# A change to a kernel

A Trainium2 kernel in Tile. Each change is traced through the code before it is run; then its result is given, and at the end why.

## The inputs

From the reference program:

~~~python
D_MODEL = 1024
BATCH = 1
SEQ = 1024
DEPTH = 2
N_MEM = 256
D_MAIN = D_MODEL
N_POOL_GROUPS = 4
POOL_WINDOWS = (2, 4, 8, 16)
POOL_GROUP = D_MAIN // N_POOL_GROUPS
FOX_HEADS = 16
FOX_HEAD_DIM = D_MAIN // FOX_HEADS
MEM_HEADS = 4
MEM_HEAD_DIM = 128
D_MEM = MEM_HEADS * MEM_HEAD_DIM
D_MIX = D_MAIN + D_MEM
D_IN = 2 * D_MIX
N_A = DEPTH // 2
N_B = DEPTH - N_A
Q_BLOCK = 128
ALPHA = (2 * DEPTH) ** 0.25
BETA = (8 * DEPTH) ** -0.25
LN_EPS = 1e-5
DEPTH_2 = 1
MIX_WIDTH = D_MODEL
GMLP_WIDTH = MIX_WIDTH // 2
RWKV_WIDTH = MIX_WIDTH - GMLP_WIDTH
HEAD_DIM = 64
GMLP_HEADS = GMLP_WIDTH // HEAD_DIM
RWKV_HEADS = RWKV_WIDTH // HEAD_DIM
CHUNK = 128
DECAY_LORA = 32
ICLR_LORA = 32
GATE_LORA = 96
RWKV_PROJ = 3 * RWKV_WIDTH + DECAY_LORA + ICLR_LORA + GATE_LORA
IN_WIDTH = 2 * GMLP_WIDTH + RWKV_PROJ
N_GROUPS = 4
EXPERTS_PER_GROUP = 8
N_EXPERTS = N_GROUPS * EXPERTS_PER_GROUP
TOP_K = 2
EXPERT_HIDDEN = 512
MOE_BLOCK = 128
RMS_EPS = 1e-6
GN_EPS = 64e-5
def setup_inputs(seed=0):
    out = dict(first_inputs(seed))
    for name, value in second_inputs(seed + 1).items():
        if name != "x":
            out[name + "_2"] = value
    return out
def setup_inputs(seed=0):
    import zlib
    import numpy as np
    out = dict(_drawn_inputs(seed))
    spreads = {}
    factors = {'mem': 2.888,
     'w_mem_kv': 2.747,
     'pool_scale': 3.359,
     'ada_b_2': 4.137,
     'norm1_g_2': 3.245,
     'gmlp_ln_w_2': 8.0,
     'gmlp_ln_b_2': 8.0,
     'gmlp_bs_2': 3.234,
     'rwkv_w2_2': 8.0,
     'rwkv_k_k_2': 21.809,
     'rwkv_k_a_2': 4.827,
     'rwkv_gn_w_2': 8.0,
     'rwkv_gn_b_2': 39.903,
     'norm2_g_2': 3.248,
     'router_group_b_2': 8.0,
     'router_expert_b_2': 25.15}
    for name, (base, spread) in spreads.items():
        noise = np.random.default_rng([zlib.crc32(name.encode()), seed]).standard_normal(out[name].shape)
        drawn = base * np.exp(spread * noise) if base else spread * noise
        out[name] = __import__('jax').numpy.asarray(drawn.astype(out[name].dtype))
    for name, factor in factors.items():
        out[name] = (out[name] * factor).astype(out[name].dtype)
    return out
~~~

## The kernel

This version passes the check below. Parts that the changes do not touch are left out, as marked.

~~~python
from contextlib import ExitStack
import numpy as np
import concourse.bass as bass
import concourse.tile as tile
from concourse import mybir
F32 = mybir.dt.float32
F32R = mybir.dt.float32r
BF16 = mybir.dt.bfloat16
I32 = mybir.dt.int32
AF = mybir.ActivationFunctionType
ALU = mybir.AluOpType
AX = mybir.AxisListType
PSUM = bass.MemoryType.PSUM
DRAM = bass.MemoryType.DRAM
S = 1024
D = 1024
NT = S // 128
KD = D // 128
ALPHA = 4.0 ** 0.25
# ... lines 20 to 24 left out
MEM_H = 4
NM = 256
N_EXP = 32
class Prog:
    def __init__(self, tc, ins, out):
# ... lines 30 to 33 left out
        self.items = []
        self.open = {}
    def pool(self, name, bufs=1, space=None, right=False):
        st = ExitStack()
        kw = {"reuse_waits": "tile", "side": "right" if right else "left"} if space is None else {"space": space}
        p = st.enter_context(self.tc.tile_pool(name=name, bufs=bufs, **kw))
        self.open[name] = st
        return p
    def close(self, *names):
        for n in names:
# ... lines 44 to 57 stand in the diff
        raws, hl = {}, {}
        def load():
            nonlocal loaded
            ap, cols, eng = specs[loaded][:3]
            t = self.raw.tile([128, 1024], F32, name="raw", tag="raw")
            self.nc.sync.dma_start(t[:ap.shape[0], :cols], ap)
            raws[loaded] = t
            loaded += 1
        def split_one():
            nonlocal split
            while loaded <= split:
                load()
            ap, cols, eng, *scale = specs[split]
            r = raws.pop(split)[:, :cols]
            if scale:
                row = scale[0]()
                rv = r.rearrange("p (k n) -> p k n", n=512)
                self.nc.gpsimd.tensor_tensor(rv, rv, row.unsqueeze(1).to_broadcast([128, cols // 512, 512]), ALU.mult)
            h = self.hl.tile([128, 1024], F32R, name="wh", tag="wh")[:, :cols]
            l = self.hl.tile([128, 1024], F32R, name="wl", tag="wl")[:, :cols]
            p = ap.shape[0]
            self.nc.scalar.copy(h[:p], r[:p])
            e = self.nc.gpsimd if eng == "g" else self.nc.vector
            e.tensor_tensor(l[:p], r[:p], h[:p].bitcast(F32), ALU.subtract)
# ... lines 82 to 90 stand in the diff
                    split_one()
                args = [hl.pop(used + j) for j in range(k)]
                used += k
                while split < want:
                    split_one()
                while loaded < min(n, split + self.raw_bufs):
                    load()
                fn(*args)
            else:
                fn()
        self.items = []
    def mm3(self, ps, ah, al, bh, bl, start, stop):
        mm = self.nc.tensor.matmul
        mm(ps, ah, bh, start=start, stop=False)
        mm(ps, ah, bl, start=False, stop=False)
        mm(ps, al, bh, start=False, stop=stop)
    def split(self, h, l, src, eng="v"):
        self.nc.scalar.copy(h, src)
        e = self.nc.gpsimd if eng == "g" else self.nc.vector
        e.tensor_tensor(l, src, h.bitcast(F32), ALU.subtract)
    def bank(self):
        return self.ps1.tile([128, 512], F32, name="mm", tag="mm")
    def banks2(self):
        return self.ps2.tile([128, 1024], F32, name="at", tag="at")
    def weave(self, dense, side, per=1):
        k = 0
        for d, (fn, specs) in enumerate(dense):
            self.add(fn, *specs)
            c = 0
            while k < len(side) and side[k][0] <= d and c < per:
# ... lines 121 to 125 left out
    def setup(self):
# ... lines 127 to 133 left out
        self.raw = self.pool("raw", self.raw_bufs)
        self.hl = self.pool("hl", self.hl_bufs)
        self.small = self.pool("small", 4)
        self.ps1 = self.pool("ps1", 2, PSUM)
# ... lines 138 to 147 left out
        self.dram = self.pool("dram", 1, DRAM)
        self.x1d = self.dram.tile([S, D], F32, name="x1d")
        self.x2d = self.dram.tile([S, D], F32, name="x2d")
    def open_xt(self):
        if "xt" not in self.open:
            self.xt = self.pool("xt", 1)
        self.xh = [self.xt.tile([128, KD, 512], F32R, name=f"xh{h}", tag=f"xh{h}") for h in range(2)]
        self.xl = [self.xt.tile([128, KD, 512], F32R, name=f"xl{h}", tag=f"xl{h}") for h in range(2)]
    def load_xt(self, src, j):
        if j == 0:
            self.open_xt()
        h, j = divmod(j, 4)
        t = self.ld.tile([128, 1024], F32, name="ld", tag="ld", bufs=2)
        tv = t.rearrange("p (k n) -> p k n", k=2)
        self.nc.sync.dma_start(tv, src[:, 2 * j:2 * j + 2, h * 512:(h + 1) * 512])
        self.split(self.xh[h][:, 2 * j:2 * j + 2], self.xl[h][:, 2 * j:2 * j + 2], tv)
    def proj(self, spec, evac, M=128):
        hold = {}
        def half(h):
            wh, wl = hold["w"]
            ps = self.bank()[:M]
            for k in range(KD):
                self.mm3(ps, wh[:, k], wl[:, k], self.xh[h][:, k], self.xl[h][:, k], k == 0, k == KD - 1)
            evac(h, ps)
        def first(w):
# ... lines 173 to 188 stand in the diff
                t = mt.tile([128, 1024], F32, name="ld", tag="ld", bufs=2)
# ... lines 190 to 204 stand in the diff
                for j in range(2):
                    k = 2 * c + j
                    s = slice(m * 128, (m + 1) * 128)
                    self.mm3(hold["ps"][m], self.memh[:, k, s], self.meml[:, k, s], wh[:, j], wl[:, j],
# ... lines 209 to 224 stand in the diff
        q, sg, P, PT = {}, {}, {}, {}
        def begin():
            self.mp = self.pool("mp", right=True)
            self.ymem = []
        def q_evac(hd):
            def f(h, ps):
                qh = self.mp.tile([128, 512], F32R, name="qh", tag="qh", bufs=3)
                ql = self.mp.tile([128, 512], F32R, name="ql", tag="ql", bufs=3)
                self.split(qh, ql, ps)
                q[hd, h] = (qh, ql)
            return f
        def g_evac(hd):
            def f(h, ps):
                sg[hd, h] = self.silu2(self.mp, ps, 3)
            return f
        def logits(u):
            hd, h = u
            qh, ql = q.pop(u)
            ps = self.banks2().rearrange("p (t m) -> p t m", t=4)
            for t in range(4):
                s = slice(t * 128, (t + 1) * 128)
                self.mm3(ps[:, t], qh[:, s], ql[:, s], self.mkh[:, hd], self.mkl[:, hd], True, True)
            st = self.small.tile([128, 16], F32, name="mst", tag="mst")
            nc.vector.reduce_max(st[:, 0:4], ps, axis=AX.X)
            nc.vector.tensor_scalar(st[:, 4:8], st[:, 0:4], -scale, None, ALU.mult)
            p = self.mp.tile([128, 4, NM], F32, name="P", tag="P", bufs=2)
            for t in range(4):
                nc.scalar.activation(p[:, t], ps[:, t], AF.Exp, bias=st[:, 4 + t:5 + t], scale=scale,
                                     accum_out=st[:, 8 + t:9 + t])
            nc.vector.reciprocal(st[:, 12:16], st[:, 8:12])
            for t in range(4):
                nc.vector.tensor_scalar(p[:, t], p[:, t], st[:, 12 + t:13 + t], None, ALU.mult)
            P[u] = p
        def turn(u):
            p = P.pop(u)
            ps = self.banks2().rearrange("p (m s) -> p m s", m=2)
            for m in range(2):
                for t in range(4):
                    nc.tensor.transpose(ps[:, m, t * 128:(t + 1) * 128], p[:, t, m * 128:(m + 1) * 128], self.ident)
            th = self.mp.tile([128, 2, 512], F32R, name="PTh", tag="PTh")
            tl = self.mp.tile([128, 2, 512], F32R, name="PTl", tag="PTl")
            self.split(th, tl, ps)
            PT[u] = (th, tl)
        def values(u):
            hd, h = u
            th, tl = PT.pop(u)
            ps = self.bank()
            for m in range(2):
                s = slice(hd * 128, (hd + 1) * 128)
                self.mm3(ps, self.mvh[:, m, s], self.mvl[:, m, s], th[:, m], tl[:, m], m == 0, m == 1)
            if h == 0:
                self.ymem.append(self.y_tile())
# ... lines 277 to 279 left out
        for hd in range(MEM_H):
            dense += self.proj((self.i["w_in"][l, 8 + hd], 1024, "g"), q_evac(hd))
            dense += self.proj((self.i["w_in"][l, 20 + hd], 1024, "g"), g_evac(hd))
        units = [(hd, h) for hd in range(MEM_H) for h in range(2)]
        side = []
        for n in range(len(units) + 2):
            fs = []
            if n < len(units):
                fs.append(lambda u=units[n]: logits(u))
            if 0 <= n - 1 < len(units):
                fs.append(lambda u=units[n - 1]: turn(u))
            if 0 <= n - 2 < len(units):
                fs.append(lambda u=units[n - 2]: values(u))
            hd, h = units[min(n, len(units) - 1)]
            side.append((4 * hd + 2 * h + 1, lambda fs=fs: [f() for f in fs]))
# ... lines 295 to 298 left out
        nc.scalar.activation(sg, ps, AF.Tanh, scale=0.5)
        nc.vector.scalar_tensor_tensor(sg, sg, 1.0, ps, op0=ALU.add, op1=ALU.mult)
        return sg
    def y_tile(self):
        return (self.yp.tile([128, 1024], F32R, name="yh", tag="yh"),
                self.yp.tile([128, 1024], F32R, name="yl", tag="yl"))
    def y_out(self, pool, y, h, ps, scale, sg):
        t = pool.tile([128, 512], F32, name="y32", tag="y32", bufs=1)
        self.nc.vector.scalar_tensor_tensor(t, ps, scale, sg, op0=ALU.mult, op1=ALU.mult)
        c = slice(h * 512, (h + 1) * 512)
# ... lines 309 to 342 stand in the diff
        return t
    def rsqrt(self, out, x, tmp):
        self.nc.gpsimd.tensor_tensor(out, x, self.nhalf[:, 0:1], ALU.pow)
    def layer_norm(self, i, gt, bt):
        nc = self.nc
        r = self.r[i]
# ... lines 349 to 356 left out
    def turn_rows(self, i, src):
        nc = self.nc
        h, o = divmod(i, 4)
        s = slice(o * 128, (o + 1) * 128)
        ps = self.banks2().rearrange("p (k t) -> p k t", k=KD)
        for k in range(KD):
            nc.tensor.transpose(ps[:, k], src[:, k * 128:(k + 1) * 128], self.ident)
        self.split(self.xh[h][:, :, s], self.xl[h][:, :, s], ps)
# ... lines 365 to 371 stand in the diff
            self.close("mp", "kv")
            rp = self.pool("r", right=True)
            self.r = [rp.tile([128, 1024], F32, name=f"r{i}") for i in range(NT)]
            for i in range(NT):
                nc.sync.dma_start(self.r[i], self.i["x"][i * 128:(i + 1) * 128])
            self.pg = self.pool("pg", right=True)
# ... lines 378 to 387 left out
        def u_evac(g, j):
            w = W[g]
            def f(h, ps):
# ... lines 391 to 402 left out
                while sh < w:
# ... lines 404 to 413 left out
                    PM[g, h] = [pg.tile([128, 2, 512], F32R, name=f"pm{a}", tag=f"pm{a}{h}", bufs=1) for a in "hl"]
                self.split(PM[g, h][0][:, j], PM[g, h][1][:, j], pm, "g")
            return f
        def g_evac(g, j):
            def f(h, ps):
                SG[g, j, h] = self.silu2(self.pg, ps, 4)
            return f
        def mix(g, w):
            wh, wl = [t.rearrange("p (k n) -> p k n", k=2) for t in w]
            for j in range(2):
                self.ymain[2 * g + j] = self.y_tile()
            for h in range(2):
                for j in range(2):
                    y = self.ymain[2 * g + j]
                    ph, pl = PM[g, h]
                    ps = self.bank()
                    s = slice(j * 128, (j + 1) * 128)
                    for k in range(2):
                        self.mm3(ps, wh[:, k, s], wl[:, k, s], ph[:, k], pl[:, k], k == 0, k == 1)
                    c = 2 * g + j
                    self.y_out(self.pg, y, h, ps, self.psc[:, c:c + 1], SG.pop((g, j, h)))
        def ug(g):
            it = []
            for j in range(2):
                it += self.proj((self.i["w_in"][0, 2 * g + j], 1024, "g"), u_evac(g, j))
            for j in range(2):
                it += self.proj((self.i["w_in"][0, 12 + 2 * g + j], 1024, "g"), g_evac(g, j))
            return it
# ... lines 442 to 444 left out
        L = u[0] + self.out_group("w_out", 0, 0, ymem, True) + [mixitem(0)] + u[1] + [mixitem(1)] + u[2][:2]
        L += self.out_group("w_out", 0, 1, lambda: [self.ymain[k] for k in range(4)], False)
        L += u[2][2:] + [mixitem(2)] + u[3] + [mixitem(3)]
        for it in L:
            self.add(it[0], *it[1])
        def end_pool():
            self.close("pg")
            self.lnp = self.pool("ln", right=True)
            self.gt = self.row(self.lnp, self.i["ln_g"][0], "gt")
            self.bt = self.row(self.lnp, self.i["ln_b"][0], "bt")
            self.open_xt()
        self.add(end_pool)
        done = []
        def last(i):
# ... lines 459 to 470 stand in the diff
        dt = self.dram.tile
        self.qd = dt([8, 2, 128, S], F32, name="qd")
        self.kd = dt([8, 2, 128, S], F32, name="kd")
        self.vd = dt([NT, 128, FOX_H, 128], F32, name="vd")
# ... lines 475 to 481 stand in the diff
            self.close("mp", "kv")
            self.st = self.pool("st", right=True)
        self.add(begin)
        hold = {}
        def qk_evac(dst, p, scale):
            def f(h, ps):
                if h == 0:
                    hold["t"] = [self.st.tile([128, S], F32R, name=f"qk{a}", tag=f"qk{a}", bufs=2) for a in "hl"]
                th, tl = hold["t"]
                c = slice(h * 512, (h + 1) * 512)
                nc.scalar.activation(th[:, c], ps, AF.Copy, scale=scale)
                nc.vector.scalar_tensor_tensor(tl[:, c], ps, scale, th[:, c].bitcast(F32), op0=ALU.mult, op1=ALU.subtract)
                if h == 1:
                    nc.sync.dma_start(dst[p, 0], th.bitcast(F32))
                    nc.sync.dma_start(dst[p, 1], tl.bitcast(F32))
            return f
        def g_evac(p):
            def f(h, ps):
                sg = self.silu2(self.st, ps, 2)
                nc.sync.dma_start(self.gd[p][:, h * 512:(h + 1) * 512], sg)
            return f
        def f_evac(h, ps):
            st = self.st
            if h == 0:
                self.fb = st.tile([16, 1], F32, name="fb")
                nc.sync.dma_start(self.fb, self.i["b_forget"])
                hold["f"] = st.tile([16, S], F32, name="fe")
                hold["c"] = [st.tile([16, 512 + S], F32, name=f"c{a}", tag=f"c{a}") for a in range(2)]
                for c in hold["c"]:
                    nc.gpsimd.memset(c[:, :512], 0.0)
            nc.scalar.activation(hold["c"][0][:, 512 + h * 512:1024 + h * 512], ps, AF.Identity, bias=self.fb)
        def f_tail():
            x, m, e = [c[:, 512:] for c in hold["c"]] + [hold["f"]]
# ... lines 515 to 518 left out
        def f_scan():
            x, m, e = [c[:, 512:] for c in hold["c"]] + [hold["f"]]
            a, b = hold["c"]
            nc.gpsimd.tensor_tensor(a[:, 512:], m, e, ALU.subtract)
            sh = 1
            while sh < S:
# ... lines 525 to 528 left out
        def v_group(g):
            hold = {}
            def quantum(i):
                h, o = divmod(i, 4)
                s = slice(o * 128, (o + 1) * 128)
                ps = self.bank()[:, :256]
                for k in range(KD):
                    wh, wl = hold["w"][k // 4]
                    self.mm3(ps, self.xh[h][:, k, s], self.xl[h][:, k, s], wh[:, k % 4], wl[:, k % 4],
                             k == 0, k == KD - 1)
                v = self.st.tile([128, 4, 2, 64], F32R, name="vst", tag="vst", bufs=3)
                self.split(v[:, :, 0], v[:, :, 1], ps.rearrange("p (a b) -> p a b", a=4))
                nc.sync.dma_start(self.vd[i][:, 4 * g:4 * g + 4], v.rearrange("p a b c -> p a (b c)").bitcast(F32))
            def start(w0, w1):
                hold["w"] = [[t.rearrange("p (k n) -> p k n", k=4) for t in w] for w in (w0, w1)]
                quantum(0)
            it = [(start, [(self.i["w_v"][g, c], 1024, "g") for c in range(2)])]
            return it + [(lambda i=i: quantum(i), []) for i in range(1, NT)]
        dense = self.proj((self.i["w_f"], KD * 16, "g"), f_evac, M=16)
# ... lines 548 to 561 left out
        def mod_unit(n, j):
# ... lines 563 to 573 left out
            for a in range(2):
                k = 2 * j + a
                s = self.cc[:, k:k + 1]
                if k == 0:
                    hold["acc"] = st.tile([128, 512], F32, name="acc", tag="acc", bufs=2)
                    nc.vector.tensor_scalar(hold["acc"], t[:, a], s, None, ALU.mult)
                else:
                    nc.vector.scalar_tensor_tensor(hold["acc"], t[:, a], s, hold["acc"], op0=ALU.mult, op1=ALU.add)
            mod_load(m + 3)
            if j == 3:
                hold["accs"] = hold.get("accs", []) + [(n, hold["acc"])]
        def mod_sum():
            n, acc = hold["accs"].pop(0)
            ps = self.bank()[:1]
# ... lines 588 to 593 left out
        for m in range(49):
            side.append((4 + m, lambda m=m: mod_unit(*divmod(m, 4))))
            if m and m % 4 == 0:
                side.append((6 + m, mod_sum))
        side.sort(key=lambda t: t[0])
        self.weave(dense, side, 2)
        self.add(lambda: self.close("st", "xt"))
    def layer1_fox(self):
        nc = self.nc
        A, B, C, V, NCB, G = {}, {}, {}, {}, {}, {}
        P, PT, O, L, T, X = {}, {}, {}, {}, {}, {}
        self.ymain = {}
        def begin():
            rp = self.pool("r", right=True)
# ... lines 608 to 620 left out
        def load_head(hd):
            p, e = divmod(hd, 2)
            s = slice(64 * e, 64 * e + 64)
# ... lines 624 to 640 left out
        def qk(u):
# ... lines 642 to 644 left out
            qs = slice(i * 128, n)
# ... lines 646 to 670 left out
        def turn(u):
            hd, i = u
            p, _ = P.pop(u)
            ps = self.banks2().rearrange("p (k t) -> p k t", t=128)
            for k in range(i + 1):
                nc.tensor.transpose(ps[:, k], p[:, k * 128:(k + 1) * 128], self.ident)
            if i % 2 == 0:
                t = {}
                for a in "hl":
                    t[a, 0] = self.fx.tile([128, 4, 256], F32R, name=f"pt{a}0", tag=f"pt{a}0", bufs=2)
                    if i >= 4:
                        t[a, 1] = self.fx.tile([128, 4, 256], F32R, name=f"pt{a}1", tag=f"pt{a}1", bufs=1)
                PT[hd, i // 2] = t
            t = PT[hd, i // 2]
            c = slice((i % 2) * 128, (i % 2) * 128 + 128)
            T[u] = []
            for q in range(2):
                k0, k1 = 4 * q, min(4 * q + 4, i + 1)
                if k1 > k0:
                    T[u].append((t["h", q][:, :k1 - k0, c], t["l", q][:, :k1 - k0, c], ps[:, k0:k1]))
            for h, l, src in T[u]:
                nc.scalar.copy(h, src)
# ... lines 693 to 695 left out
        def values(hd, b):
            p, e = divmod(hd, 2)
            t = PT.pop((hd, b))
            ps = self.bank()[:, :256]
            v = V[hd]
            n = 2 * b + 2
            for k in range(n):
                c = slice(0, 256) if k < n - 1 else slice(128, 256)
# ... lines 704 to 713 left out
        def values_o(hd, b):
# ... lines 715 to 717 left out
            if b == 3 and e == 1:
# ... lines 719 to 721 left out
                self.split(y[0], y[1], o, "g")
# ... lines 723 to 728 left out
        def step(n):
# ... lines 730 to 735 left out
            if old:
                turn(old)
# ... lines 738 to 751 left out
        mem = self.out_group("w_out", 1, 0, lambda: self.ymem, True)
        g0 = self.out_group("w_out", 1, 1, lambda: [self.ymain[k] for k in range(4)], False)
        dense = {}
        for j, it in enumerate(mem):
            dense.setdefault(4 + j, []).append(it)
        for j, it in enumerate(g0):
            dense.setdefault(68 + j, []).append(it)
        for n, f in enumerate(side):
            self.add(f)
            for it in dense.get(n, []):
                self.add(it[0], *it[1])
        def end_fox():
            self.close("fx")
            self.ln = ln = self.pool("ln", right=True)
            self.gt = self.row(ln, self.i["ln_g"][1], "gt")
            self.bt = self.row(ln, self.i["ln_b"][1], "bt")
            self.g1 = self.row(ln, self.i["norm1_g"], "g1")
            sc = self.row(ln, self.modd[:, D:2 * D], "sc")
            self.b1 = self.row(ln, self.modd[:, 0:D], "b1")
            nc.vector.scalar_tensor_tensor(self.g1, sc, 1.0, self.g1, op0=ALU.add, op1=ALU.mult)
            self.open_xt()
        self.add(end_fox)
        Hn = {}
        def last(i):
            self.layer_norm(i, self.gt, self.bt)
            nc.sync.dma_start(self.x2d[i * 128:(i + 1) * 128], self.r[i])
            Hn[i] = h = self.ln.tile([128, D], F32, name="hn", tag="hn", bufs=3)
# ... lines 779 to 790 stand in the diff
        st = self.small.tile([128, 4], F32, name="rst", tag="rst")
        nc.scalar.activation(out, x, AF.Square, accum_out=st[:, 0:1])
        nc.vector.tensor_scalar(st[:, 1:2], st[:, 0:1], 1.0 / D, RMS_EPS, ALU.mult, ALU.add)
        self.rsqrt(st[:, 2:3], st[:, 1:2], None)
        nc.vector.scalar_tensor_tensor(out, x, st[:, 2:3], g, op0=ALU.mult, op1=ALU.mult)
    def proj_rows(self, spec, evac):
        hold = {}
        def quantum(i):
            h, o = divmod(i, 4)
            s = slice(o * 128, (o + 1) * 128)
            ps = self.bank()[:, :256]
            for k in range(KD):
                wh, wl = hold["w"][k // 4]
                self.mm3(ps, self.xh[h][:, k, s], self.xl[h][:, k, s], wh[:, k % 4], wl[:, k % 4],
                         k == 0, k == KD - 1)
            evac(i, ps)
        def start(w0, w1):
            hold["w"] = [[t.rearrange("p (k n) -> p k n", k=4) for t in w] for w in (w0, w1)]
            quantum(0)
        it = [(start, [(spec[c], 1024, "g") for c in range(2)])]
        return it + [(lambda i=i: quantum(i), []) for i in range(1, NT)]
# ... lines 812 to 816 left out
    def rwkv_front(self):
        nc = self.nc
        V, G, A = nc.vector, nc.gpsimd, nc.scalar
        dt = self.dram.tile
        sp = {n: dt([8, 128, 4, 128], F32, name=n + "d") for n in ("at", "bt", "kt", "rt", "vt")}
        sp.update({n: dt([4, 128, S], F32, name=n + "d") for n in ("bon", "gate", "E")})
# ... lines 823 to 827 left out
        def begin():
            self.w2 = self.pool("w2", right=True)
# ... lines 830 to 839 left out
            for e in range(2):
                q = slice(64 * e, 64 * e + 64)
# ... lines 842 to 846 left out
            rw = self.rw = self.pool("rw", right=True)
            for n in ("mu", "mu1", "mu2", "w0", "a0", "k_k", "k_a", "r_k"):
# ... lines 849 to 852 left out
            for n in ("w0", "a0"):
                V.tensor_scalar(w[n], w[n], 0.5, None, ALU.mult)
            for n, p in (("wa", 64), ("g2", 96)):
                r = rw.tile([p, 512], F32, name=n, tag="lw", bufs=1)
                nc.sync.dma_start(r, self.i[n])
                w[n] = [rw.tile([p, 512], F32R, name=n + a) for a in "hl"]
                self.split(w[n][0], w[n][1], r)
# ... lines 860 to 865 left out
        def shift(h, ps, dst, mu, omu, ca):
            c = slice(h * 512, (h + 1) * 512)
# ... lines 868 to 874 left out
        def t4(n, bufs=1):
# ... lines 876 to 879 left out
            def f(h, ps):
                if h == 0:
                    Z[n, p] = t4("z", 3)
                k = 4 * "rkv".index(n) + p
                shift(h, ps, Z[n, p], w["mu"][:, k:k + 1], w["omu"][:, k:k + 1], w["ca"][k])
                if n == "v" and h == 1:
                    out("vt", p, Z[n, p])
            return f
        def l1_evac(h, ps):
# ... lines 889 to 891 left out
            if h == 1:
                t = w["t1"]
                A.activation(t[0:32], t[0:32], AF.Tanh)
                self.split(w["z1"][0], w["z1"][1], t[:64])
        def l2_evac(h, ps):
# ... lines 897 to 900 left out
            if h == 1:
# ... lines 902 to 904 left out
                self.split(w["z2"][0], w["z2"][1], t)
        def lora(wt, zt, rows, p):
            ps = self.banks2()
            m = slice(p * 128, (p + 1) * 128)
            for h in range(2):
                c = slice(h * 512, (h + 1) * 512)
                self.mm3(ps[:, c], wt[0][rows, m], wt[1][rows, m], zt[0][rows, c], zt[1][rows, c], True, True)
# ... lines 912 to 914 left out
        def out(n, p, t):
            if n in ("bon", "gate", "E"):
# ... lines 917 to 919 left out
        def blocks(src):
            ps = self.banks2()
            for h in range(2):
                c = slice(h * 512, (h + 1) * 512)
                nc.tensor.matmul(ps[:, c], self.one, src[:, c], start=True, stop=True)
            return ps
        def s_decay(p):
# ... lines 927 to 929 left out
            A.activation(t, lora(w["wa"], w["z1"], slice(0, 32), p), AF.Tanh, bias=w["w0"][:, p:p + 1], scale=0.5)
            a = O["A", p] = self.iv.tile([128, S], F32, name="A", tag="prod", bufs=2)
            A.activation(a, lora(w["wa"], w["z1"], slice(32, 64), p), AF.Tanh, bias=w["a0"][:, p:p + 1], scale=0.5)
# ... lines 933 to 1020 left out
    def rwkv_inverse(self):
# ... lines 1022 to 1037 left out
        def step(t, b):
            T, L = w["T"][:, b], w["L"][:, b]
# ... lines 1040 to 1055 left out
    def gmlp_proj(self):
# ... lines 1057 to 1063 left out
            def f(i, ps):
                t = self.gu if which == "u" else self.gv
                nc.scalar.activation(t[:, i, g * 256:(g + 1) * 256], ps, AF.Gelu_apprx_tanh)
            return f
        it = []
# ... lines 1069 to 1072 left out
    def gmlp_mix(self):
        nc = self.nc
        w = {}
        def begin():
            self.ya = [self.xt.tile([128, 4, S], F32R, name="ya" + a, tag=f"xh{k}") for k, a in enumerate("hl")]
# ... lines 1078 to 1106 left out
        def turn(i):
            if i == 0:
                self.close("gx")
            ps = self.bank().rearrange("p (k t) -> p k t", k=4)
            for k in range(4):
                nc.tensor.transpose(ps[:, k], self.gu[:, i, k * 128:(k + 1) * 128], self.ident)
            c = slice(i * 128, (i + 1) * 128)
            self.split(self.ya[0][:, :, c], self.ya[1][:, :, c], ps)
        return setup, begin, [lambda i=i: norm(i) for i in range(NT)], [lambda i=i: cut(i) for i in range(NT)], [lambda h=h: mix(h) for h in range(8)], \
            [lambda i=i: turn(i) for i in range(NT)]
    def rwkv_merge(self):
# ... lines 1118 to 1125 left out
        def tile(n):
            return self.mg.tile([128, 16, 32], F32, name=n, tag=n, bufs=2)
# ... lines 1128 to 1143 left out
        def first(p):
# ... lines 1145 to 1160 left out
    def rwkv_chain(self):
# ... lines 1162 to 1177 left out
        def load(g):
# ... lines 1179 to 1189 left out
            for o in range(2):
# ... lines 1191 to 1194 left out
                T = w["T", c] = cw.tile([64, 8, 64], F32, name="T2", tag="T2", bufs=4)
# ... lines 1196 to 1248 left out
        def c3(c):
# ... lines 1250 to 1253 left out
            for s in (slice(0, 4), slice(4, 8)):
                V.tensor_tensor(n[HI, s], ps[:, s], w["Sw"][HI, s], ALU.add)
        def out(c):
            g, o = divmod(c, 2)
            ps = self.bank()[:, 0:256].rearrange("v (p t) -> v p t", p=4)
# ... lines 1259 to 1282 left out
    def rwkv_out(self):
# ... lines 1284 to 1286 left out
        def begin():
# ... lines 1288 to 1291 left out
            self.yb = [self.xt.tile([128, 4, S], F32R, name="yb" + a, tag=f"xl{k}") for k, a in enumerate("hl")]
        def load(p, h):
            c = slice(h * 512, (h + 1) * 512)
            for n in ("bon", "gate"):
                t = w[n, p, h] = self.po.tile([128, 512], F32, name=n, tag=n, bufs=2)
                nc.sync.dma_start(t, self.sp[n][p][:, c])
        def one(p, h):
            c = slice(h * 512, (h + 1) * 512)
            y = self.Yt[:, p, c]
            ps = self.bank()
# ... lines 1302 to 1305 left out
        def two(p, h):
            c = slice(h * 512, (h + 1) * 512)
            y, sq = self.Yt[:, p, c], w.pop(("q", p, h))
            ps = self.bank()
# ... lines 1310 to 1315 left out
            V.tensor_tensor(y, y, w.pop(("gate", p, h)), ALU.mult)
            self.split(self.yb[0][:, p, c], self.yb[1][:, p, c], y)
        return begin, [(lambda p=p, h=h: load(p, h), lambda p=p, h=h: one(p, h), lambda p=p, h=h: two(p, h))
                       for h in range(2) for p in range(4)]
    def block2(self):
# ... lines 1321 to 1331 left out
        side.append((nf - 1, gb))
        side.append((nf + 4, gs))
        d, left = 14, 0.0
        side.append((d, inv[0]))
        for k, f in enumerate(inv[1:-1]):
            t = 1 + k // 2
            cost = 0.2 + 0.0022 * t * t
            while left < cost:
# ... lines 1340 to 1342 left out
            side.append((d, f))
        d += 1
        side.append((d, inv[-1]))
        side.append((d, mb))
        side.append((d, ml[0]))
        side.append((d, ml[1]))
        for i in range(NT):
            side.append((d + 1 + i, gnorm[i]))
        d += 4
        for p in range(4):
            side.append((d + 2 * p, m1[p]))
            side.append((d + 2 * p + 1, m2[p]))
            if p + 2 < 4:
                side.append((d + 2 * p + 1, ml[p + 2]))
        side.append((d + 8, me))
        side = [x for _, x in sorted(enumerate(side), key=lambda t: (t[1][0], t[0]))]
# ... lines 1359 to 1366 left out
        def begin_r():
            self.close("cw")
            rp = self.pool("r", right=True)
# ... lines 1370 to 1372 left out
            self.gate1 = self.row(rp, self.modd[:, 2 * D:3 * D], "gate1")
# ... lines 1374 to 1376 left out
        self.fence()
# ... lines 1378 to 1383 left out
    def block2_out(self):
        nc = self.nc
        V, G, PE = nc.vector, nc.gpsimd, nc.tensor
        self.h2d = self.dram.tile([S, D], F32, name="h2d")
        self.ymd = self.dram.tile([2 * S, D], F32, name="ymd")
        w, Hn, HT = {}, {}, {}
        def begin():
            self.close("po", "ch")
            self.raw2 = self.pool("raw2", self.raw2_bufs, right=True)
            ln = self.ln = self.pool("ln", right=True)
            w["g"] = self.row(ln, self.i["norm2_g"], "g2n")
            sc = self.row(ln, self.modd[:, 4 * D:5 * D], "sc2")
            w["b"] = self.row(ln, self.modd[:, 3 * D:4 * D], "b2n")
            V.scalar_tensor_tensor(w["g"], sc, 1.0, w["g"], op0=ALU.add, op1=ALU.mult)
            w["rw"] = ln.tile([128, KD, 36], F32, name="rw")
            nc.sync.dma_start(w["rw"], self.i["w_r"].rearrange("p (k n) -> p k n", k=KD))
            w["rb"] = self.row(ln, self.i["b_r"], "rb")
            self.rt = self.small
            self.lg = self.w2.tile([128, NT, 36], F32, name="lg")
        def last(i):
            h = Hn[i] = self.ln.tile([128, D], F32, name="hn", tag="hn", bufs=2)
            self.rms_rows(h, self.r[i], w["g"])
            G.tensor_tensor(h, h, w["b"], ALU.add)
            nc.sync.dma_start(self.h2d[i * 128:(i + 1) * 128], h)
        def turn(i):
            h = Hn.pop(i)
            ps = self.banks2().rearrange("p (k t) -> p k t", k=KD)
            for k in range(KD):
                PE.transpose(ps[:, k], h[:, k * 128:(k + 1) * 128], self.ident)
            t = HT[i] = self.ln.tile([128, KD, 128], F32, name="hT", tag="hT", bufs=2)
            nc.scalar.copy(t, ps)
        def logits(i):
            t = HT.pop(i)
            ps = self.bank()[:, :36]
            for k in range(KD):
                PE.matmul(ps, t[:, k], w["rw"][:, k], start=(k == 0), stop=(k == KD - 1))
            V.tensor_tensor(self.lg[:, i], ps, w["rb"], ALU.add)
        self.add(begin)
# ... lines 1422 to 1440 stand in the diff
        for e in range(N_EXP + 1):
            seq += [(e, 0, c) for c in range(4)]
            if e:
                seq += [(e - 1, 2, c) for c in range(4)]
            seq += [(e, 1, c) for c in range(4)]
        return seq + [(N_EXP, 2, c) for c in range(4)]
    def moe_load(self, ap=None):
        k = self.n_load
        if ap is None:
# ... lines 1450 to 1454 left out
        t = (self.raw2 if k % n < self.raw2_bufs else self.raw).tile([128, 1024], F32, name="raw", tag="raw")
# ... lines 1456 to 1458 left out
    def moe_split(self):
# ... lines 1460 to 1464 left out
        h = pool.tile([128, 1024], F32R, name="wh", tag="wh")
        l = pool.tile([128, 1024], F32R, name="wl", tag="wl")
        self.split(h, l, self.raws.pop(k), "g" if k % 12 in (1, 3, 6, 8, 11) else "v")
        self.hls[k] = (h, l)
        self.n_split += 1
    def route(self):
# ... lines 1471 to 1477 left out
        self.g2row = self.row(mo, self.modd[:, 5 * D:6 * D], "gate2")
# ... lines 1479 to 1484 left out
        self.wt = mo.tile([128, N_EXP + 1], F32, name="wt")
# ... lines 1486 to 1512 left out
        ex = T([NT, 4], "ex")
        V.tensor_tensor(ex, gl, gm.unsqueeze(2).to_broadcast([128, NT, 4]), ALU.subtract)
        A.activation(ex, ex, AF.Exp)
        gs = T([NT], "gs")
        V.tensor_reduce(gs, ex, axis=AX.X, op=ALU.add)
# ... lines 1518 to 1525 left out
        for k, o in enumerate((o1, o2)):
# ... lines 1527 to 1529 left out
            O.append(t.rearrange("p i g e -> p i (g e)"))
        ob = T([NT, N_EXP], "ob", BF16)
        V.tensor_tensor(ob, O[0], O[1], ALU.add)
        pos = self.bank()[:, :NT * N_EXP].rearrange("p (i e) -> p i e", i=NT)
        cnt = self.bank()[:, :N_EXP]
# ... lines 1535 to 1558 left out
        tab = self.bank()[:, :2 * N_EXP]
# ... lines 1560 to 1565 left out
        self.slots(*[t[:, :N_EXP] for t in (self.gi, self.si, self.wt)], tab[:, :N_EXP], tab[:, N_EXP:], rt)
# ... lines 1567 to 1576 left out
        while sh < N_EXP:
# ... lines 1578 to 1597 left out
    def slots(self, gi, si, wt, s, w, pool):
# ... lines 1599 to 1634 left out
        ps = self.banks2().rearrange("p (k t) -> p k t", k=KD)
# ... lines 1636 to 1648 left out
        self.nc.scalar.activation(sg, ps, AF.Tanh, scale=0.5)
        self.nc.vector.scalar_tensor_tensor(sg, sg, 1.0, ps, op0=ALU.add, op1=ALU.mult)
        return sg
    def a_up(self, sg, ps):
        self.nc.vector.scalar_tensor_tensor(sg, sg, 0.5, ps, op0=ALU.mult, op1=ALU.mult)
    def a_turn(self, a):
        ps = self.bank().rearrange("p (k t) -> p k t", k=4)
# ... lines 1656 to 1667 left out
        self.nc.vector.scalar_tensor_tensor(y, ps, wt, self.g2row, op0=ALU.mult, op1=ALU.mult)
# ... lines 1669 to 1677 left out
        for _ in range(self.hl_bufs):
# ... lines 1679 to 1720 left out
    def overflow(self):
# ... lines 1722 to 1726 left out
        with self.tc.For_i(0, n, 1) as j:
# ... lines 1728 to 1738 left out
            gi, si, wt = [t[:, N_EXP:] for t in (self.gi, self.si, self.wt)]
# ... lines 1740 to 1757 left out
    def final(self):
# ... lines 1759 to 1763 left out
        ys = [[f.tile([128, D], F32, name=f"fy{k}{i}") for k in range(2)] for i in range(NT)]
# ... lines 1765 to 1861 left out
def kernel(**inputs):
# ... lines 1863 to 1866 left out
    for name, a in layout(inputs).items():
        a = np.ascontiguousarray(a)
        key = f"in_{name}_dram"
# ... lines 1870 to 1876 left out
~~~

## The check

Each version is built for the chip and then run in the instruction-level simulator with its race detector on. The run must end, and the outputs must be finite and agree with the reference within bounds. A version can fail by a data race, a semaphore race, a deadlock, NaN or inf, wrong values, a read of memory that it has not written, or a refusal by the build. The simulator fills memory that was never written with NaN and refuses most reads of bytes that still belong to an earlier tile. Tile gives a tile its slot at its first write; tiles of one tag take their slots in the order in which the code first writes them, while other ready work may be reordered; a deadlock over slots is found when the kernel is built.

## Change 1, to the kernel above

~~~diff
--- before.py
+++ after.py
@@ -44,14 +44,15 @@
             self.open.pop(n).close()
     def add(self, fn, *specs):
         self.items.append((fn, specs))
-    def fence(self):
-        self.items.append((None, ()))
+    def fence(self, n=0):
+        self.items.append((None, n))
     def emit(self):
         specs, fences = [], []
         for fn, ss in self.items:
             if fn is None:
                 fences.append(len(specs))
-            specs += ss
+            else:
+                specs += ss
         n = len(specs)
         fences.append(n)
         loaded, split, used = 0, 0, 0
@@ -82,9 +83,11 @@
             hl[split] = (h, l)
             split += 1
         for fn, ss in self.items:
-            k = len(ss)
+            k = 0 if fn is None else len(ss)
             if fn is None:
                 fences.pop(0)
+                while split < min(n, used + ss, fences[0]):
+                    split_one()
             elif k:
                 want = min(fences[0], used + k + self.ahead)
                 while split < used + k:
@@ -173,16 +176,16 @@
             hold["w"] = [t.rearrange("p (k n) -> p k n", k=KD) for t in w]
             half(0)
         return [(first, [spec]), (lambda: half(1), [])]
-    def mem_kv(self, l, between=None):
-        nc = self.nc
+    def mem_kv(self, between):
+        nc = self.nc
+        self.kvd = self.dram.tile([128, 4, 1024], F32, name="kvd")
+        w = {}
         def begin():
             self.yp = self.pool("y", 4, right=True)
-            self.kv = self.pool("kv", right=True)
+            self.open_kv()
             mt = self.ld = self.pool("memT", right=True)
-            self.mkh = self.kv.tile([128, MEM_H, NM], F32R, name="mkh")
-            self.mkl = self.kv.tile([128, MEM_H, NM], F32R, name="mkl")
-            self.mvh = self.kv.tile([128, 2, 512], F32R, name="mvh")
-            self.mvl = self.kv.tile([128, 2, 512], F32R, name="mvl")
+            w[0] = self.kvt
+            w[1] = mt.tile([128, 4, 1024], F32R, name="kv1")
             self.memh = mt.tile([128, KD, NM], F32R, name="memh")
             self.meml = mt.tile([128, KD, NM], F32R, name="meml")
             for j in range(2):
@@ -190,15 +193,16 @@
                 tv = t.rearrange("p (k n) -> p k n", k=4)
                 nc.sync.dma_start(tv, self.i["memT"][:, 4 * j:4 * j + 4])
                 self.split(self.memh[:, 4 * j:4 * j + 4], self.meml[:, 4 * j:4 * j + 4], tv)
-        def mk(h, w):
-            wh, wl = [t.rearrange("p (k n) -> p k n", k=KD) for t in w]
+        def mk(l, h, wt):
+            wh, wl = [t.rearrange("p (k n) -> p k n", k=KD) for t in wt]
             ps = self.bank()[:, :NM]
             for k in range(KD):
                 self.mm3(ps, wh[:, k], wl[:, k], self.memh[:, k], self.meml[:, k], k == 0, k == KD - 1)
-            self.split(self.mkh[:, h], self.mkl[:, h], ps)
+            s = slice(h * NM, (h + 1) * NM)
+            self.split(w[l][:, 0, s], w[l][:, 1, s], ps)
         hold = {}
-        def mv(c, w):
-            wh, wl = [t.rearrange("p (k n) -> p k n", k=2) for t in w]
+        def mv(l, c, wt):
+            wh, wl = [t.rearrange("p (k n) -> p k n", k=2) for t in wt]
             if c == 0:
                 hold["ps"] = [self.bank() for _ in range(2)]
             for m in range(2):
@@ -209,16 +213,27 @@
                              k == 0, k == KD - 1)
             if c == 3:
                 for m in range(2):
-                    self.split(self.mvh[:, m], self.mvl[:, m], hold["ps"][m])
+                    s = slice(m * 512, (m + 1) * 512)
+                    self.split(w[l][:, 2, s], w[l][:, 3, s], hold["ps"][m])
+                if l == 1:
+                    nc.sync.dma_start(self.kvd, w[1].bitcast(F32))
         self.add(begin)
-        for c in range(8):
-            if c < 4:
-                self.add(lambda w, h=c: mk(h, w), (self.i["w_mk"][l, c], 1024, "v"))
-            else:
-                self.add(lambda w, c=c - 4: mv(c, w), (self.i["w_mv"][l, c - 4], 1024, "v"))
-            if between is not None:
-                self.add(lambda c=c: between(c))
+        n = 0
+        for l in (1, 0):
+            for c in range(8):
+                if c < 4:
+                    self.add(lambda t, l=l, h=c: mk(l, h, t), (self.i["w_mk"][l, c], 1024, "v"))
+                else:
+                    self.add(lambda t, l=l, c=c - 4: mv(l, c, t), (self.i["w_mv"][l, c - 4], 1024, "v"))
+                if n % 2 == 1:
+                    self.add(lambda c=n // 2: between(c))
+                n += 1
         self.add(lambda: self.close("memT"))
+    def open_kv(self):
+        self.kv = self.pool("kv", right=True)
+        t = self.kvt = self.kv.tile([128, 4, 1024], F32R, name="kvt")
+        self.mkh, self.mkl = [t[:, k].rearrange("p (h m) -> p h m", h=MEM_H) for k in (0, 1)]
+        self.mvh, self.mvl = [t[:, k].rearrange("p (m n) -> p m n", m=2) for k in (2, 3)]
     def mem_attention(self, l):
         nc = self.nc
         scale = 128.0 ** -0.5
@@ -309,34 +324,46 @@
         self.split(y[0][:, c], y[1][:, c], t, "g")
     def out_group(self, wname, l, g, ys, first, last=None, row=None):
         nc = self.nc
-        items = []
-        for half in range(2):
-            hold = {}
-            def quantum(i, half, hold):
-                ps = self.bank()
-                for k in range(4):
-                    wh, wl = hold["w"][k // 2]
-                    yh, yl = ys()[k]
-                    s = slice(i * 128, (i + 1) * 128)
-                    self.mm3(ps, yh[:, s], yl[:, s], wh[:, k % 2], wl[:, k % 2], k == 0, k == 3)
-                r = self.r[i][:, half * 512:(half + 1) * 512]
-                if first is None:
-                    nc.vector.tensor_tensor(r, ps, r, ALU.add)
-                elif first:
-                    nc.vector.scalar_tensor_tensor(r, r, ALPHA, ps, op0=ALU.mult, op1=ALU.add)
-                else:
-                    nc.vector.tensor_tensor(r, ps, r, ALU.add)
-                if last is not None and half == 1:
-                    last(i)
-            def start(w0, w1, half=half, hold=hold):
-                hold["w"] = [[t.rearrange("p (k n) -> p k n", k=2) for t in w] for w in (w0, w1)]
-                quantum(0, half, hold)
+        hold = {}
+        def quantum(i, half):
+            ps = self.bank()
+            for k in range(4):
+                wh, wl = hold[half][k // 2]
+                yh, yl = ys()[k]
+                s = slice(i * 128, (i + 1) * 128)
+                self.mm3(ps, yh[:, s], yl[:, s], wh[:, k % 2], wl[:, k % 2], k == 0, k == 3)
+            r = self.r[i][:, half * 512:(half + 1) * 512]
+            if first:
+                nc.vector.scalar_tensor_tensor(r, r, ALPHA, ps, op0=ALU.mult, op1=ALU.add)
+            else:
+                nc.vector.tensor_tensor(r, ps, r, ALU.add)
+            if last is not None and half == 1:
+                last(i)
+        def start(i, half, w0, w1):
+            hold[half] = [[t.rearrange("p (k n) -> p k n", k=2) for t in w] for w in (w0, w1)]
+            quantum(i, half)
+        def item(i, half):
+            if i:
+                return (lambda: quantum(i, half), [])
             ap = self.i[wname][l, g, half] if l is not None else self.i[wname][g, half]
-            ex = [] if row is None else [lambda half=half: row()[:, half * 512:(half + 1) * 512]]
-            items.append((start, [(ap[0], 1024, "g", *ex), (ap[1], 1024, "g", *ex)]))
-            for i in range(1, NT):
-                items.append((lambda i=i, half=half, hold=hold: quantum(i, half, hold), []))
-        return items
+            ex = [] if row is None else [lambda: row()[:, half * 512:(half + 1) * 512]]
+            return (lambda w0, w1: start(i, half, w0, w1), [(ap[0], 1024, "g", *ex), (ap[1], 1024, "g", *ex)])
+        if last is None:
+            return [item(i, half) for half in range(2) for i in range(NT)]
+        order = [(0, 0), (1, 0), (0, 1), (1, 1)] + [(i, half) for i in range(2, NT) for half in range(2)]
+        return [item(i, half) for i, half in order]
+    def out_rows(self, items, *fs):
+        done = [2, 3] + [2 * i + 1 for i in range(2, NT)]
+        todo = sorted(((done[i] + lag, k, i, f) for k, (lag, f) in enumerate(fs) for i in range(NT)), key=lambda t: t[:3])
+        for n, it in enumerate(items):
+            self.add(it[0], *it[1])
+            if n == len(items) - 2:
+                self.fence(2)
+            while todo and todo[0][0] <= n:
+                _, _, i, f = todo.pop(0)
+                self.add(lambda i=i, f=f: f(i))
+        for _, _, i, f in todo:
+            self.add(lambda i=i, f=f: f(i))
     def row(self, pool, src, name):
         t = pool.tile([128, src.shape[-1]], F32, name=name)
         self.nc.sync.dma_start(t, bass.AP(tensor=src.tensor, offset=src.offset, ap=[[0, 128], [1, src.shape[-1]]]))
@@ -365,7 +392,7 @@
     def layer0(self):
         nc = self.nc
         W = (2, 4, 8, 16)
-        self.mem_kv(0, lambda c: self.load_xt(self.i["xT"], c))
+        self.mem_kv(lambda c: self.load_xt(self.i["xT"], c))
         d, s = self.mem_attention(0)
         self.weave(d, s)
         def begin_r():
@@ -459,12 +486,7 @@
             self.layer_norm(i, self.gt, self.bt)
             nc.sync.dma_start(self.x1d[i * 128:(i + 1) * 128], self.r[i])
         og = self.out_group("w_out", 0, 2, lambda: [self.ymain[k] for k in range(4, 8)], False, last)
-        for n, it in enumerate(og):
-            self.add(it[0], *it[1])
-            if n - 8 >= 2:
-                self.add(lambda i=n - 10: self.turn_rows(i, self.r[i]))
-        for i in (6, 7):
-            self.add(lambda i=i: self.turn_rows(i, self.r[i]))
+        self.out_rows(og, (3, lambda i: self.turn_rows(i, self.r[i])))
         self.add(lambda: self.close("ln", "r", "y"))
     def layer1_proj(self):
         nc = self.nc
@@ -475,7 +497,11 @@
         self.gd = dt([8, 128, S], F32, name="gd")
         self.ncd = dt([FOX_H, S], F32, name="ncd")
         self.modd = dt([1, 6 * D], F32, name="modd")
-        self.mem_kv(1)
+        def mem():
+            self.yp = self.pool("y", 4, right=True)
+            self.open_kv()
+            nc.sync.dma_start(self.kvt.bitcast(F32), self.kvd)
+        self.add(mem)
         d, s = self.mem_attention(1)
         self.weave(d, s)
         def begin():
@@ -779,12 +805,7 @@
             self.rms_rows(h, self.r[i], self.g1)
             nc.gpsimd.tensor_tensor(h, h, self.b1, ALU.add)
         og = self.out_group("w_out", 1, 2, lambda: [self.ymain[k] for k in range(4, 8)], False, last)
-        for n, it in enumerate(og):
-            self.add(it[0], *it[1])
-            if n - 8 >= 2:
-                self.add(lambda i=n - 10: self.turn_rows(i, Hn[i]))
-        for i in (6, 7):
-            self.add(lambda i=i: self.turn_rows(i, Hn[i]))
+        self.out_rows(og, (4, lambda i: self.turn_rows(i, Hn[i])))
         self.add(lambda: self.close("ln", "r", "y"))
     def rms_rows(self, out, x, g):
         nc = self.nc
@@ -1422,19 +1443,11 @@
         gate = lambda: self.gate1
         ya = lambda: [(self.ya[0][:, k], self.ya[1][:, k]) for k in range(4)]
         yb = lambda: [(self.yb[0][:, k], self.yb[1][:, k]) for k in range(4)]
-        for it in self.out_group("w_out2", None, 0, ya, None, row=gate):
+        for it in self.out_group("w_out2", None, 0, ya, False, row=gate):
             self.add(it[0], *it[1])
         for _ in range(self.raw2_bufs):
             self.add(self.moe_load)
-        for n, it in enumerate(self.out_group("w_out2", None, 1, yb, None, last, row=gate)):
-            self.add(it[0], *it[1])
-            if n - 9 >= 0:
-                self.add(lambda i=n - 9: turn(i))
-            if n - 10 >= 0:
-                self.add(lambda i=n - 10: logits(i))
-        self.add(lambda: turn(7))
-        self.add(lambda: logits(6))
-        self.add(lambda: logits(7))
+        self.out_rows(self.out_group("w_out2", None, 1, yb, False, last, row=gate), (2, turn), (4, logits))
         self.add(lambda: self.close("ln", "xt"))
     def moe_sequence(self):
         seq = []
~~~

### Trace

1. The hunks in order.
 - `fence(n=0)` stores an integer as the item's second member. `emit` skips `specs +=` for it and, at a fence, splits up to `n` further weights into tags wh/wl.
 - `mem_kv` computes keys and values for both layers in layer0. Layer 0 goes to `kvt`, layer 1 to `kv1` in the memT pool, which is then copied to the DRAM tile `kvd`.
 - `open_kv` makes one [128,4,1024] tile with four views.
 - `out_group` interleaves its halves when `last` is given.
 - `out_rows` schedules the follow-up work by lags.
 - layer1 loads `kvd` instead of recomputing.
 - Three callers move to `out_rows`. `first=None` becomes `False`.

2. Does the integer break `emit`? The first loop now has `else: specs += ss`, and the second has `k = 0 if fn is None else len(ss)`. After `fences.pop(0)`, `fences[0]` exists because `fences.append(n)` closes the list. With n=0 the loop bound is at most `used`, and split is never below used, so the old plain fence does nothing new. For n=2, `hl.pop(used + j)` later finds the early-split entries by index. Sound.

3. Can a fence split run a scale too early? Only the w_out2 specs carry `row()`, which reads `gate1`, set in `begin_r`. The fence in layer1's output precedes block2's specs, and the plain `self.fence()` stands before block2_out. The layer0 and layer1 fences therefore split unscaled specs, and `fences[0]` caps them.

4. Interleaved order and `done`. The order is 0:(0,0), 1:(1,0), 2:(0,1), 3:(1,1), 4:(2,0), 5:(2,1), up to 14:(7,0), 15:(7,1). `done = [2, 3] + [2 * i + 1 ...]` gives 2,3,5,7,9,11,13,15, which matches. Items (0,0) and (0,1) carry two specs each and set `hold[half]` before (1,half) reads it. `last(i)` runs at half 1, after (i,0) has updated the other 512 columns. Row 0 shows this at items 0 and 2, row 7 at items 14 and 15.

5. Weight slots. From item 2 to item 14 both halves are live, so four wh and four wl tiles are held. Does anything ask for a fifth? `want = min(fences[0], ...)` stops at the group's last spec, since the fence is recorded after the group's specs. The fence sits between items 14 and 15, when half 0's two tiles have had their last reader. The two new splits take those slots, and item 15 reads only half 1. With four slots this closes. With three, the fourth split would wait on a reader that comes later, a deadlock. The value of `hl_bufs` is in a left-out line. The fence count of 2 fits a ring of four, but the printed code does not prove it.

6. Do the early splits block the engines? They wait on the PE's item 14, which needs one of two ps1 banks freed by Vector evacuations of earlier items. None of those depends on the splits, so no cycle forms.

7. Row tiles in layer1: `hn` has 3 buffers, lag 4. Allocations come at items 2,3,5,7,9,11,13,15 and turns at 6,7,9,11,13,15, then the flush. h3 at item 7 needs h0, whose turn was emitted after item 6. h4 at 9 needs h1, turned at 7. h7 at 15 needs h4, turned at 13. Every release precedes the reuse in code order.

8. block2_out: `hn` has 2 buffers, turn lag 2. Turns come at 4,5,7,9,11,13,15,17. h2 at item 5 needs turn 0 at 4; h3 at 7 needs turn 1 at 5; h7 at 15 needs turn 5 at 13. `hT` has 2 buffers: logits 0 is at 6, logits 1 at 7, and turn 2 at 7 sorts ahead of logits 1 by k. It takes hT0's slot, already read at 6. Turn 3 at 9 takes hT1's, read at 7. In the flush, turn 7 comes first and takes hT5's slot, read by logits 5 at 15. No cycle.

9. layer0, lag 3: turn 0 at 5, turn 3 at 10, turn 7 in the flush, each after `last(i)`. `xh`/`xl` columns are disjoint per i, and `close("ln","r","y")` follows the flush.

10. mem_kv loops. n runs 0..15; odd n calls `between(n // 2)`, hence c=0..7 once each. `load_xt(0)` opens xt, and the ld tiles come from memT, closed only after n=15. `mv` with c==0 takes both ps1 banks and keeps them to c=3; `load_xt` uses no PSUM. Layer 0's `mk` allocates a bank only after layer 1's splits have been emitted. Each value bank holds one accumulation group with its own start, so the zero-region hazard described on the PSUM page of the Trainium skill does not arise.

11. Are all bytes of `kv1` written before the DMA? Rows 0 and 1 get four slices of 256, rows 2 and 3 two slices of 512: all 4096 elements. The DMA is emitted at l=1, c=3 after those splits, and Tile orders it on them. Views agree: key h lies at h*256, value m at m*512, matching `"p (h m)"` and `"p (m n)"`.

12. layer1 load: `nc.sync.dma_start(self.kvt.bitcast(F32), self.kvd)`. Both sides are float32 after the bitcast, so no cast is asked of the SP queue; the DMA page of the Trainium skill reserves casts to GpSimd. The bytes are the copied h and l pair, already rounded as float32r, as `qk_evac` stores its own pair. Both accesses go through the tile `kvd`, so the read waits for the write. Pools y and kv open in the earlier order, mp after them, and `close("mp", "kv")` still matches.

13. Space. The mem phase grows by `kv1`, 16 KiB: y 32 + kv 16 + memT (8+8+8+16=40) + xt 64 = 152 KiB beside raw, hl and constants. layer1's end holds y 32 + r 32 + xt 64 + ln (five rows 20 + hn 12) = 160 KiB beside the same pools and already fits. So the smaller sum fits too.

14. `first=False` takes the same add as the old `None` branch, so w_out2 values are unchanged.

15. Weighing: no printed line yields a fault. The riskiest new access is the doubled weight holding in `out_rows`, closed by the cap `min(fences[0], used + k + self.ahead)` and the fence before item 15, given at least four slots. Second is the DRAM round trip of `kvd`, ordered by Tile. If it fails, a slot deadlock is the likeliest way. The forecast is a pass.

Verdict before the run: it passes the check (chance of passing: 84 in 100).

### Result

The version passed the check.

## Why change 1 passed

A near version deadlocked:

~~~text
DeadlockException: Deadlock detected!
Tile raw_3519 (needed by I-3520, InstDMACopy from kernel.py::63) is waiting for a slot of tag 'raw' (without tag= or offset=, a tile's tag is its name) of pool 'raw' (bufs=2); all of that tag's slots are held by raw_3479, raw_3481.
Tile wh_3511 (needed by I-3513, InstTensorCopy from kernel.py::79) is waiting for a slot of tag 'wh' (without tag= or offset=, a tile's tag is its name) of pool 'hl' (bufs=4); all of that tag's slots are held by wh_3343, wh_3405, wh_3471, wh_3475.
[cut]
~~~

From that version to this one:

~~~diff
--- before.py
+++ after.py
@@ -45,6 +45,6 @@
     def add(self, fn, *specs):
         self.items.append((fn, specs))
-    def fence(self):
-        self.items.append((None, ()))
+    def fence(self, n=0):
+        self.items.append((None, n))
     def emit(self):
         specs, fences = [], []
@@ -52,5 +52,6 @@
             if fn is None:
                 fences.append(len(specs))
-            specs += ss
+            else:
+                specs += ss
         n = len(specs)
         fences.append(n)
@@ -83,7 +84,9 @@
             split += 1
         for fn, ss in self.items:
-            k = len(ss)
+            k = 0 if fn is None else len(ss)
             if fn is None:
                 fences.pop(0)
+                while split < min(n, used + ss, fences[0]):
+                    split_one()
             elif k:
                 want = min(fences[0], used + k + self.ahead)
@@ -355,4 +358,6 @@
         for n, it in enumerate(items):
             self.add(it[0], *it[1])
+            if n == len(items) - 2:
+                self.fence(2)
             while todo and todo[0][0] <= n:
                 _, _, i, f = todo.pop(0)
~~~

The place most easily broken is the `wh`/`wl` ring. In an `out_rows` group the halves interleave: items 0 and 2 each take two weights, and half 0's pair is still read at item 14, `(7, 0)`. From item 2 to item 14 four pairs are live, and the message gives pool `hl` `bufs=4`.

`emit` also splits ahead: `want = min(fences[0], used + k + self.ahead)`. In the near version `out_rows` sets no fence, so the split of a later weight was written while both halves were live. The message shows it: `wh_3511` waits while four tiles hold every slot, and `raw_3519` waits behind it with `bufs=2` raw tiles full. The four holders are likely the two halves. The cycle probably closes because that `scalar.copy` stands ahead of later ScalarE work (`turn_rows` splits) which PE needs before item 14; the cut message does not show this leg.

`if n == len(items) - 2:` with `self.fence(2)` places the fence after item 14. `fences[0]` then caps the look-ahead at the group's four specs, and `while split < min(n, used + ss, fences[0]):` splits two more only once item 14, half 0's last reader, is written. Item 15 reads half 1 alone.

The rule, from the code and the message: a tile's slot must be released by readers not queued behind its own first write. The old kernel ran the halves one after the other, so only two pairs were live beside the look-ahead.

On a chip. No chip run of this version is shown, and a pass in the simulator leaves that open.

The trace in hindsight. The forecast was right. Step 5 decided it: four live pairs, the cap by `fences[0]`, the fence between items 14 and 15. Recounted: lags in steps 7 to 9, the 4096 elements of step 11 and the sums 152 and 160 KiB of step 13 all agree with the code. 

Step 5 left `hl_bufs` open; the near version's message prints `bufs=4`, which settles it. Step 3 rested partly on left-out lines around `begin_r`, and step 13 on unprinted sizes of raw, hl and constants; the pass settles both for this build. Step 6 argued that no cycle forms; the build agrees.

To carry over. When loops over weight halves are interleaved so both stay live, count the live tiles against the ring and check that the look-ahead is capped until the last reader of the first half has been written.
